# A change to a kernel

A Trainium2 kernel in Tile. Each change is traced through the code before it is run; then its result is given, and at the end why.

## The inputs

From the reference program:

~~~python
D_MODEL = 2048
BATCH = 1
SEQ = 256
DEPTH = 1
N_META = 16
LN_EPS = 1e-5
ALPHA = (2 * DEPTH) ** 0.25
BETA = (8 * DEPTH) ** -0.25
POOL_WINDOWS = (2, 4, 8, 16)
N_POOL_GROUPS = len(POOL_WINDOWS)
POOL_GROUP_DIM = D_MODEL // 8
POOL_WIDTH = N_POOL_GROUPS * POOL_GROUP_DIM
SSD_HEAD_DIM = 64
SSD_WIDTH = 3 * D_MODEL // 2
SSD_HEADS = SSD_WIDTH // SSD_HEAD_DIM
SSD_GROUPS = 8
SSD_STATE = 128
CONV_K = 4
CHUNK = 128
DT_MIN = 0.001
DT_MAX = 0.1
CONV_DIM = SSD_WIDTH + 2 * SSD_GROUPS * SSD_STATE
MIX_WIDTH = POOL_WIDTH + SSD_WIDTH
IN_WIDTH = POOL_WIDTH + SSD_WIDTH + CONV_DIM + SSD_HEADS
PEER_HEADS = 8
PEER_NKEYS = 128
PEER_EXPERTS = PEER_NKEYS * PEER_NKEYS
PEER_TOPK = 16
PEER_QDIM = 256
PEER_BLOCK = 256
kernel_name = "hymba_pool_ssd_peer_deepnorm"
_first_inputs = setup_inputs
_narrow_inputs = setup_inputs
~~~

The reference program's inputs, by name, type and shape:

~~~text
x: float32 [1, 256, 2048]
meta_tokens: float32 [16, 2048]
ln_in_g: float32 [2048]
ln_in_b: float32 [2048]
w_in: float32 [1, 2048, 9264]
pool_w: float32 [1, 4, 256, 256]
pool_scale: float32 [1, 1024]
conv_w: float32 [1, 4, 5120]
conv_b: float32 [1, 5120]
dt_bias: float32 [1, 48]
A_log: float32 [1, 48]
D_skip: float32 [1, 48]
ssd_norm_g: float32 [1, 3072]
w_out: float32 [1, 4096, 2048]
ln1_g: float32 [1, 2048]
ln1_b: float32 [1, 2048]
peer_wq: float32 [1, 2048, 2048]
peer_keys: float32 [1, 2, 128, 128]
peer_u: float32 [1, 16384, 2048]
peer_v: float32 [1, 16384, 2048]
ln2_g: float32 [1, 2048]
ln2_b: float32 [1, 2048]
~~~

## The kernel

This version passes the check below. Parts that the changes do not touch are left out, as marked.

~~~python
import math
from contextlib import ExitStack
import numpy as np
import concourse.bass as bass
import concourse.tile as tile
from concourse import mybir
from concourse.masks import make_identity
from concourse._compat import with_exitstack
F32 = mybir.dt.float32
F32R = mybir.dt.float32r
F16 = mybir.dt.float16
U32 = mybir.dt.uint32
AF = mybir.ActivationFunctionType
ALU = mybir.AluOpType
AX = mybir.AxisListType
PSUM = bass.MemoryType.PSUM
DRAM = bass.MemoryType.DRAM
P = 128
NMETA = 16
NL1 = 3
NLB = 4
NDB = 2
HALF = {1: (64, P - NDB, 52, 12, 39), 0: (0, 64, 53, 13, 40)}
ROW = 257
DB = {h: HALF[h][2] * P for h in HALF}
T = 256
L = NMETA + T
D = 2048
KC = D // P
EPS = 1e-5
ALPHA = 2.0 ** 0.25
NH = 48
NG = 8
RH = 6
NEG = -3.0e38
GSC = 16384.0
# ... lines 37 to 39 left out
def tile_layer(ctx: ExitStack, tc: tile.TileContext, x, meta, pk, pk48, w_in, w_dt, w_pool,
# ... lines 41 to 43 left out
    const = ctx.enter_context(tc.tile_pool(name="const", bufs=1))
    wst = ctx.enter_context(tc.tile_pool(name="wst", bufs=3))
    psp = ctx.enter_context(tc.tile_pool(name="psp", bufs=8, space=PSUM))
    dram = ctx.enter_context(tc.tile_pool(name="dram", bufs=1, space=DRAM))
    def ps_tile(name):
        return psp.tile([P, 512], F32, tag="ps", name=name)
    AHEAD = 3
    RT_TICKS = 3
    W_ORDER = [w_dt[kh] for kh in range(2)]
    W_ORDER += [w_in[j, kh] for j in range(72) for kh in range(2)]
    W_ORDER += [w_out[k * P:(k + 1) * P, dh * 1024:(dh + 1) * 1024] for dh in range(2) for k in range(32)]
    W_ORDER += [wq[j, kh] for j in range(16) for kh in range(2)]
    W_ORDER += [u[b, kh] for b in range(P) for kh in range(2)]
    def slot_blocks(half, end):
        _, _, n, s, e = HALF[half]
        a, ab, b = list(range(s)), list(range(s, e)), list(range(e, n))
        late = b[len(b) - end:]
        rest = a + b[:len(b) - end]
        seq = []
        while ab or rest:
            if ab:
                seq.append((ab.pop(0), (0, 1)))
            if rest:
                k = rest.pop(0)
                seq.append((k, (0,) if k < s else (1,)))
        return [(half, k, tts) for k, tts in seq] + [(half, k, (1,)) for k in late]
    V_BLOCKS = [("d", b, (0, 1)) for b in range(P - NDB, P)] + slot_blocks(1, 0) + slot_blocks(0, NLB)
    LOOP_AT = NDB + HALF[1][2]
    for i, (what, b, _) in enumerate(V_BLOCKS):
        for dh in range(2):
            W_ORDER.append(v[b * P:(b + 1) * P, dh * 1024:(dh + 1) * 1024] if what == "d" else (i, dh))
    issued = []
    used = [0]
    held = {}
    def next_unit():
        while len(issued) < min(used[0] + 1 + AHEAD, len(W_ORDER)):
# ... lines 80 to 84 left out
            else:
                n = src.shape[-1]
                raw = wst.tile([P, 1024], F32, tag="raw", name="raw", bufs=3)
                nc.sync.dma_start(raw[:, :n], src)
            wh = wp.tile([P, 1024], F32R, tag="wh", name="wh", bufs=wb)
            wl = wp.tile([P, 1024], F32R, tag="wl", name="wl", bufs=wb)
# ... lines 91 to 97 left out
    side = []
    def tick(n=1):
        while n and side:
            try:
                next(side[0])
                n -= 1
            except StopIteration:
                side.pop(0)
    def drain():
        tick(1 << 30)
    def split(dh, dl, src):
        act.copy(dh, src)
        dve.tensor_sub(dl, src, dh.bitcast(F32))
    ident = const.tile([P, P], F32, name="ident")
    make_identity(nc, ident)
    mixs = ExitStack()
    mixp = mixs.enter_context(tc.tile_pool(name="mixp", bufs=1))
    pkt = mixp.tile([P, C_END], F32, name="pkt")
    pool.dma_start(pkt, pk)
    pkh = const.tile([NH, 2], F32, name="pkh")
    pool.dma_start(pkh, pk48)
    eps_t = const.tile([P, 1], F32, name="eps_t")
    dve.memset(eps_t, EPS)
    mv_in = const.tile([P, 2, 2], F32, name="mv_in")
    rs_in = const.tile([P, 2], F32, name="rs_in")
    def col(base, i):
        return pkt[:, base + i:base + i + 1]
    def rstd_of(dst, var, n=P, scale=1.0):
        act.activation(dst, var, AF.Sqrt, bias=eps_t[:n], scale=scale)
        dve.reciprocal(dst, dst)
    def split(dh, dl, src):
        act.copy(dh, src)
        dve.tensor_sub(dl, src, dh.bitcast(F32))
    def normed_T(dh, dl, k, ps, n, gbase, bbase, bp):
        full = bp.tile([P, L], F32, tag="full", name="full", bufs=3)
        if k % 2:
            act.activation(full[:, :n], ps[:, :n], AF.Identity, bias=col(bbase, k), scale=col(gbase, k))
            act.copy(dh, full[:, :n])
        else:
            act.activation(dh, ps[:, :n], AF.Identity, bias=col(bbase, k), scale=col(gbase, k))
            dve.tensor_scalar(full[:, :n], ps[:, :n], col(gbase, k), col(bbase, k), ALU.mult, ALU.add)
        dve.tensor_sub(dl, full[:, :n], dh.bitcast(F32))
    mixH = mixp.tile([P, 32, T], F32R, name="mixH")
    mixL = mixp.tile([P, 32, T], F32R, name="mixL")
    front = ExitStack()
    hTp = front.enter_context(tc.tile_pool(name="hTp", bufs=1))
    hTH = hTp.tile([P, KC, L], F32R, name="hTH")
    hTL = hTp.tile([P, KC, L], F32R, name="hTL")
    with tc.tile_pool(name="ln0", bufs=1) as lp:
        xm = lp.tile([NMETA, D], F32, name="xm")
        xmq = lp.tile([NMETA, D], F32, name="xmq")
        xs = [lp.tile([P, D], F32, name=f"x0_{i}") for i in range(2)]
        st = lp.tile([P, 2, 4, 6], F32, name="st")
        sm = lp.tile([NMETA, 4], F32, name="sm")
        nb = lp.tile([P, 2], F32, name="nb")
# ... lines 153 to 158 left out
        act.activation(xmq, xm, AF.Identity, accum_out=sm[:, 0:1])
# ... lines 160 to 186 left out
    sp = front.enter_context(tc.tile_pool(name="ssd", bufs=2, reuse_waits="tile"))
    mask = sp.tile([P, 416], F32, name="mask", bufs=1)
    pool.memset(mask, 1.0)
    for c0, n, base in ((0, 256, 16), (256, 144, 0), (400, 16, 0)):
        pool.affine_select(mask[:, c0:c0 + n], mask[:, c0:c0 + n], [[1, n]], ALU.is_ge, 0.0,
                           base=base, channel_multiplier=-1)
    ones = sp.tile([P, L], F32, name="ones", bufs=1)
    pool.memset(ones, 1.0)
    def mm_unit(ps, xh, xl, kh, m, n, t0=0):
        wh, wl = next_unit()
        for w, xx, first, last in ((wh, xh, kh == 0, False), (wh, xl, False, False), (wl, xh, False, kh == 1)):
            for k in range(8):
                pe.matmul(ps[:m, :n], w[:, k * m:(k + 1) * m], xx[:, kh * 8 + k, t0:],
                          start=first and k == 0, stop=last and k == 7)
    def proj(t0, m=P):
        ps = ps_tile("psj")
        for kh in range(2):
            mm_unit(ps, hTH, hTL, kh, m, L - t0, t0)
            tick()
        return ps
    dtT = sp.tile([NH, L], F32, name="dtT", bufs=1)
    cT = sp.tile([NH, L], F32, name="cT", bufs=1)
    cdt = sp.tile([P, 3, 2, NH], F32, name="cdt", bufs=1)
    cd = dram.tile([NH, L], F32, name="cd")
    STILE = ((0, P), (P, P), (2 * P, NMETA))
    def dt_steps(ps):
        t0, t1, t2, t3 = (sp.tile([NH, L], F32, tag="y", name="dtt", bufs=4) for _ in range(4))
# ... lines 214 to 217 left out
        a = sp.tile([NH, 1], F32, name="a48", bufs=1)
# ... lines 219 to 236 left out
    def dt_nat_steps():
        for i, (s0, n) in enumerate(STILE):
            pt = ps_tile("pt")
            pe.transpose(pt[:n, 0:NH], cT[:, s0:s0 + n], ident[:NH, :NH])
            pe.transpose(pt[:n, NH:2 * NH], dtT[:, s0:s0 + n], ident[:NH, :NH])
            dve.tensor_copy(cdt[:n, i].rearrange("p a b -> p (a b)"), pt[:n, :2 * NH])
            yield
    def pool_in(gi):
        w = 2 << gi
        t0 = (NMETA + 1 - w) // 2 * 2
        m0, n = NMETA - t0, L - t0
        pooled = []
        for cc in range(2):
            ps = proj(t0)
            pt = sp.tile([P, L], F32, tag="acc", name="pp", bufs=3)
# ... lines 252 to 254 left out
            for j in range(gi + 1):
                s2 = sp.tile([P, L], F32, tag="pw", name="pw", bufs=2)
# ... lines 257 to 259 left out
            po = sp.tile([P, T], F32, tag="po", name="po", bufs=4)
# ... lines 261 to 263 left out
    def pool_steps(gi, pooled):
        wp = sp.tile([P, 2, 256], F32, tag="wp", name="wp", bufs=1)
        pool.dma_start(wp, w_pool[gi])
        yield
        for dc in range(2):
# ... lines 269 to 272 left out
            mt = sp.tile([P, T], F32, tag="mt", name="mt")
# ... lines 274 to 276 left out
    def conv(ch, t0, tag, bufs):
        ps = proj(t0)
        n = L - t0
        acc = sp.tile([P, L], F32, tag="acc", name="acc", bufs=3)
        act.activation(acc[:, :n], ps[:, :n], AF.Identity, bias=col(C_CB, ch), scale=col(C_CW, 4 * ch + 3))
        for j in (1, 2, 3):
            dve.scalar_tensor_tensor(acc[:, j:n], ps[:, :n - j], col(C_CW, 4 * ch + 3 - j), acc[:, j:n],
                                     ALU.mult, ALU.add)
        d0 = 0 if t0 == 0 else NMETA - t0
        o = sp.tile([P, n - d0], F32, tag=tag, name=tag, bufs=bufs)
        act.activation(o, acc[:, d0:n], AF.Silu)
        return o
    def group_steps(g, bT, cc, xT, zs):
        clb = sp.tile([P, RH, L], F32, tag="clb", name="clb", bufs=1)
        pool.dma_start(clb, cd[g * RH:(g + 1) * RH, :].partition_broadcast(P))
        ps = ps_tile("pcb")
# ... lines 293 to 295 left out
        cb = sp.tile([P, 416], F32, tag="cb", name="cb")
# ... lines 297 to 300 left out
        for i, (s0, n) in enumerate(STILE):
# ... lines 302 to 304 left out
            xi = sp.tile([n, 3 * P], F32, tag=f"xd{i}", name=f"xd{i}", bufs=2 if i < 2 else 1)
# ... lines 306 to 312 left out
        def decay(j):
            e = sp.tile([P, 2, 400], F32, tag="e", name="e", bufs=2)
            ec = sp.tile([NMETA, 2, 16], F32, tag="ec", name="ec")
# ... lines 316 to 327 left out
        def weigh(j):
            e, ec = es[j]
            dve.tensor_mul(e, e, cb[:, None, :400].to_broadcast([P, 2, 400]))
            dve.tensor_mul(ec, ec, cb[:NMETA, None, 400:].to_broadcast([NMETA, 2, 16]))
# ... lines 332 to 335 left out
        for j in range(3):
# ... lines 337 to 341 left out
            py = ps_tile("py")
# ... lines 343 to 347 left out
            y = sp.tile([P, L], F32, tag="y", name="y", bufs=4)[:, :T]
            dve.scalar_tensor_tensor(y, xT[j][:, NMETA:], col(C_DS, 3 * g + j), py[:, :T], ALU.mult, ALU.add)
            dve.tensor_mul(y, y, zs[j])
            sq = sp.tile([P, T], F32, tag="sq", name="sq")
# ... lines 352 to 361 left out
        rt = sp.tile([P, T], F32, tag="rt", name="rt", bufs=1)
# ... lines 363 to 365 left out
        for j in range(3):
            m = 8 + 3 * g + j
            mt = sp.tile([P, T], F32, tag="mt", name="mt")
# ... lines 369 to 371 left out
    ps = ps_tile("psj")
# ... lines 373 to 379 left out
    for g in range(NG):
# ... lines 381 to 385 left out
        for j in range(3):
            pz = proj(NMETA)
            z = sp.tile([P, T], F32, tag="zs", name="zs", bufs=4)
            act.activation(z, pz[:, :T], AF.Silu)
            zs.append(z)
    h1d = dram.tile([2, P, D], F32, name="h1d")
    def hold(first, n, hp):
        for i in range(first, first + n):
            held[i] = (hp, n)
    def wide_pass(units, lhs, po, body=None, LAST=3):
        def mms(i, cols, ops):
            mh, ml, wh, wl = ops
            for mm, w, first, last in ((mh, wh, i == 0, False), (ml, wh, False, False),
                                       (mh, wl, False, i == len(units) - 1)):
                for tt, n in cols:
                    pe.matmul(po[tt][n], mm[:, tt * P:(tt + 1) * P], w[:, n * 512:(n + 1) * 512],
                              start=first, stop=last)
        late = []
# ... lines 404 to 422 left out
    def w_out_body(i):
        tick()
        if i == 20:
            drain()
            front.close()
            lp = ln1.enter_context(tc.tile_pool(name="ln1", bufs=1, reuse_waits="tile"))
            lnp.append(lp)
            gb = [lp.tile([P, D], F32, tag=f"gb{q}", name=f"gb{q}") for q in range(2)]
            for q in range(2):
                pool.dma_start(gb[q], ln_nat[q:q + 1, :].partition_broadcast(P))
            for tt in range(2):
                h = lp.tile([P, D], F32, tag=f"h{tt}", name=f"h{tt}")
# ... lines 435 to 439 left out
                sts.append(lp.tile([P, 4, 6], F32, name=f"sts{tt}"))
            for q in range(2):
                gb1.append(lp.tile([P, D], F32, tag=f"gb{q}", name=f"g1b{q}"))
# ... lines 443 to 445 left out
    def w_out_body1(i):
        if i == 0:
            h1ps.append(ctx.enter_context(tc.tile_pool(name="h1p", bufs=1, side="right", reuse_waits="tile")))
            h1ps.append(h1ps[0].tile([P, KC, T], F32R, tag="h1H", name="h1H"))
            h1ps.append(h1ps[0].tile([P, KC, T], F32R, tag="h1L", name="h1L"))
            lw = lws.enter_context(tc.tile_pool(name="lw", bufs=1, side="right", reuse_waits="tile"))
            hold(2 + 144 + 64 - NL1, NL1, lw)
    for dh in range(2):
        po = [[ps_tile("pso") for _ in range(2)] for _ in range(2)]
        wp = wide_pass(range(32), lambda k: (mixH[:, k], mixL[:, k]), po, w_out_body if dh == 0 else w_out_body1,
                  LAST=0 if dh == 0 else NL1)
        for tt in range(2):
# ... lines 458 to 465 left out
    h1p, h1H, h1L = h1ps
    mv = lp.tile([P, 2, 2], F32, name="mv1")
    rs = lp.tile([P, 2], F32, name="rs1")
    nb1 = lp.tile([P, 2], F32, name="nb1")
    for tt in range(2):
# ... lines 471 to 482 left out
        ps = ps_tile("pst1")
        for tt in range(2):
            pe.transpose(ps[:, tt * P:(tt + 1) * P], hs[tt][:, k * P:(k + 1) * P], ident)
        normed_T(h1H[:, k], h1L[:, k], k, ps, T, C_L1G, C_L1B, lp)
    a_half = [None, None]
    def nat_steps():
        for tt in range(2):
            pool.tensor_mul(hs[tt], hs[tt], gb1[0])
            yield
            pool.tensor_add(hs[tt], hs[tt], gb1[1])
            pool.dma_start(h1d[tt], hs[tt])
            yield
    def u_block(b):
        ps = ps_tile("psu")
        for kh in range(2):
            mm_unit(ps, h1H, h1L, kh, P, T)
        if b < 64:
            act.activation(a_half[0][:, b, :T], ps[:, :T], AF.Gelu)
        else:
            act.activation(ps[:, :T], ps[:, :T], AF.Gelu)
            g = a_half[1][:, b - 64, :T]
            dve.tensor_mul(g if b < P - NDB else a_dense[:, b - (P - NDB)], g, ps[:, :T])
    acd = {h: dram.tile([DB[h] + 64 * P, ROW], F32, name=f"acd{h}") for h in HALF}
    counts = [None, None]
    pos = [None, None]
    bounds = [None, None]
    def number(half):
        pool.iota(a_half[half].bitcast(U32)[:, :, T], [[P, 64]], base=half * 64 * P, channel_multiplier=1)
    def slot_steps(half):
        lo, hi, nblk, s, e = HALF[half]
        n = hi - lo
        cnt = counts[half][:, :2 * 64].rearrange("p (t i) -> p t i", i=64)[:, :, :n]
        f = ohp.tile([P, 2, 64], F32, tag="o1", name="f", bufs=2)[:, :, :n]
        m = ohp.tile([P, 3, 64], F32, tag="o2", name="m", bufs=2)[:, :, :n]
        cs = ohp.tile([P, 3, 64], F32, tag="o2", name="cs", bufs=2)[:, :, :n]
        den = ohp.tile([P, 64], F32, tag="o1", name="den", bufs=2)[:, :n]
        sm = slp.tile([P, 16], F32, tag="sm", name="slsm")
        ones_s = ohp.tile([P, P], F16, tag="oe", name="ones_s", bufs=2)
        tri = ohp.tile([P, P], F16, tag="oe", name="tri", bufs=2)
        pool.memset(ones_s, 1.0)
        pool.affine_select(tri, ones_s, [[1, P]], ALU.is_ge, 0.0, base=-1, channel_multiplier=-1)
        pool.iota(den, [[P, n]], base=DB[half], channel_multiplier=1, allow_small_or_imprecise_dtypes=True)
        dve.tensor_scalar(f, cnt, 1.0, None, ALU.min)
        dve.tensor_mul(m[:, 1], f[:, 0], f[:, 1])
        dve.tensor_sub(m[:, 0], f[:, 0], m[:, 1])
        dve.tensor_sub(m[:, 2], f[:, 1], m[:, 1])
        for c in range(3):
            dve.tensor_tensor_scan(cs[:, c], ones_s[:, :n], m[:, c], 0.0, ALU.mult, ALU.add)
        tot = slp.tile([P, 4], F16, tag="tot", name="tot")
        dve.tensor_copy(tot[:, 0:3], cs[:, :, n - 1])
        yield
        ps = ps_tile("psl")
        pe.matmul(ps[:, 0:3], tri, tot[:, 0:3], start=True, stop=True)
        pe.matmul(ps[:, 4:7], ones_s, tot[:, 0:3], start=True, stop=True)
        dve.tensor_copy(sm[:, 3:6], ps[:, 4:7])
        dve.tensor_add(sm[:, 4:5], sm[:, 4:5], sm[:, 3:4])
        dve.tensor_add(sm[:, 5:6], sm[:, 5:6], sm[:, 4:5])
        dve.tensor_scalar(sm[:, 8:11], ps[:, 0:3], 1.0, None, ALU.subtract)
        dve.tensor_add(sm[:, 9:11], sm[:, 9:11], sm[:, 3:5])
        dve.tensor_scalar(sm[:, 12:13], sm[:, 3:4], float(s * P), None, ALU.is_ge)
        for c, most in ((4, e), (5, nblk)):
            dve.scalar_tensor_tensor(sm[:, 12:13], sm[:, c:c + 1], float(most * P), sm[:, 12:13],
                                     ALU.is_le, ALU.mult)
        fits = sm[:, 12:13]
        bd = const.tile([1, 1], mybir.dt.int32, name=f"bound{half}")
        dve.tensor_scalar(bd, fits[0:1], float(-n), float(n), ALU.mult, ALU.add)
        bounds[half] = bd
        yield
        for c in range(3):
            dve.scalar_tensor_tensor(cs[:, c], cs[:, c], sm[:, 8 + c:9 + c], m[:, c], ALU.add, ALU.mult)
            if c:
                dve.tensor_add(cs[:, 0], cs[:, 0], cs[:, c])
                dve.tensor_add(m[:, 0], m[:, 0], m[:, c])
        dve.tensor_scalar(m[:, 0], m[:, 0], fits, None, ALU.mult)
        dve.tensor_sub(cs[:, 0], cs[:, 0], den)
        dve.tensor_mul(cs[:, 0], cs[:, 0], m[:, 0])
        dve.tensor_add(cs[:, 0], cs[:, 0], den)
        po = slp.tile([P, 64], U32, name=f"pos{half}", bufs=1)
        dve.tensor_copy(po[:, :n], cs[:, 0])
        pos[half] = po
        yield
    def scatter(half, b):
        i = pool.indirect_dma_start(
            out=acd[half][:, :], out_offset=bass.IndirectOffsetOnAxis(ap=pos[half][:, b:b + 1], axis=0),
            in_=a_half[half][:, b, :], in_offset=None)
        i = getattr(i, "ins", i)
        if b:
            tc.declare_no_dep(i, group=f"rows{half}", reason="rows of their own")
        tc.add_to_no_dep_group(f"rows{half}", i)
    def zero_steps():
        z = rp.tile([P, ROW], F32, name="zero")
        pool.memset(z, 0.0)
        yield
        per = 7
        for h in HALF:
            for k in range(0, DB[h] // P, per):
                n = min(per, DB[h] // P - k)
                pool.dma_start(acd[h][k * P:(k + n) * P, :].rearrange("(r p) c -> p r c", p=P),
                               z[:, None, :].to_broadcast([P, n, ROW]))
                yield
    def gate_steps(half):
        io = iota[:, half * 64:(half + 1) * 64]
        pg = None
        ohs = []
        for t0 in range(0, T + 4, 4):
            if t0 < T:
                o2 = ohp.tile([P, 4, P], F16, tag="o2", name="o2", bufs=2)
                oe = ohp.tile([P, 4, 64], F16, tag="oe", name="oe", bufs=2)
                o1 = ohp.tile([P, 4, 2, 64], F16, tag="o1", name="o1", bufs=2)
                i1, i2 = (it[:, t0:t0 + 4].unsqueeze(2) for it in iT)
                dve.tensor_tensor(o2, iota[:, None, :].to_broadcast([P, 4, P]), i2.to_broadcast([P, 4, P]),
                                  ALU.is_equal)
                dve.tensor_tensor(oe, io[:, None, :].to_broadcast([P, 4, 64]), i1.to_broadcast([P, 4, 64]),
                                  ALU.is_equal)
                (pool if half else dve).tensor_mul(o1, oe.unsqueeze(2).to_broadcast([P, 4, 2, 64]),
                               gT[:, t0:t0 + 4, :].unsqueeze(3).to_broadcast([P, 4, 2, 64]))
                ohs.append((o2, o1, oe))
            if t0 >= 4:
                o2, o1, oe = ohs.pop(0)
                s = t0 - 4
                if s == 0:
                    counts[half] = ps_tile("pcnt")
                if s % 8 == 0:
                    pg = ps_tile("pg")
                for j in range(4):
                    t = s + j
                    c = t // P * 64
                    pe.matmul(counts[half][:, c:c + 64], o2[:, j], oe[:, j], start=t % P == 0,
                              stop=t % P == P - 1)
                for j in range(4):
                    c = (s % 8 + j) * 64
                    for q in range(2):
                        pe.matmul(pg[:, c:c + 64], o2[:, j], o1[:, j, q], start=q == 0, stop=q == 1)
                if s % 8 == 4:
                    av = a_half[half][:, :, s - 4:s + 4].rearrange("p i t -> p t i")
                    pv = pg.rearrange("p (t i) -> p t i", i=64)
                    if half == 0:
                        dve.scalar_tensor_tensor(av, pv, 1.0 / GSC, av, ALU.mult, ALU.mult)
                    else:
                        act.activation(av, pv, AF.Copy, scale=1.0 / GSC)
            yield
    rps = ExitStack()
    ap1s = ExitStack()
    rp = rps.enter_context(tc.tile_pool(name="route", bufs=1, side="right", reuse_waits="tile"))
    kt = rp.tile([P, 2, P], F32, name="kt")
    pool.dma_start(kt, keys)
    qT = rp.tile([P, 16, T], F32, name="qT")
    r_i = [rp.tile([P, 2, P], F32, name=f"ri{i}") for i in range(2)]
    r_c = rp.tile([P, 2, P], F32, name="rc")
    iota = const.tile([P, P], F16, name="iota")
    pool.iota(iota, [[1, P]], base=0, channel_multiplier=0, allow_small_or_imprecise_dtypes=True)
    def route_steps(h):
        for tt in range(2):
            sc = rp.tile([P, 2, P], F32, tag="sc", name="sc", bufs=2)
# ... lines 637 to 642 left out
            vv = rp.tile([P, 2, 16], F32, tag="vv", name="vv", bufs=2)
            ii = rp.tile([P, 2, 16], U32, tag="ii", name="ii", bufs=2)
            fi = rp.tile([P, 2, 16], F32, tag="fi", name="fi", bufs=2)
            for i in range(2):
                wk = rp.tile([P, P], F32, tag="wk", name="wk", bufs=2)
# ... lines 648 to 654 left out
            cand = rp.tile([P, 16, 16], F32, tag="cand", name="cand", bufs=2)
# ... lines 656 to 658 left out
            cw = rp.tile([P, 256], F32, tag="cw", name="cw", bufs=1)
            ci = rp.tile([P, 16], U32, tag="ci", name="ci", bufs=2)
# ... lines 661 to 668 left out
            for i in range(2):
                pi = rp.tile([P, 16], U32, tag="pi", name="pi", bufs=2)
                pf = rp.tile([P, 16], F32, tag="pf", name="pf", bufs=2)
# ... lines 672 to 676 left out
                eq = rp.tile([P, 16, 16], F32, tag="eq", name="eq", bufs=2)
# ... lines 678 to 682 left out
    def softmax_steps():
        for tt in range(2):
            c3 = r_c[:, tt].rearrange("p (h k) -> p h k", k=16)
            mx = rp.tile([P, 8], F32, tag="mx", name="mx")
# ... lines 687 to 689 left out
            sm = rp.tile([P, 8], F32, tag="sm", name="sm")
# ... lines 691 to 700 left out
            gs = rp.tile([P, P], F32, tag="gs", name="gs")
# ... lines 702 to 706 left out
        ps = ps_tile("psq1")
# ... lines 708 to 719 left out
    ohp = ctx.enter_context(tc.tile_pool(name="ohp", bufs=3))
    slp = ctx.enter_context(tc.tile_pool(name="slots", bufs=1))
    a_dense = slp.tile([P, NDB, T], F32, name="a_dense")
    ap0s = ExitStack()
    ap0 = ap0s.enter_context(tc.tile_pool(name="ap0", bufs=1, reuse_waits="tile"))
    a_half[0] = ap0.tile([P, 64, ROW], F32, name="a0")
    number(0)
    iT = [ohp.tile([P, T], F16, name=f"iT{i}", bufs=1) for i in range(2)]
    gT = ohp.tile([P, T, 2], F16, name="gT", bufs=1)
    for b in range(64):
        u_block(b)
        if a_half[1] is None:
            tick(RT_TICKS)
            if not side:
                rps.close()
                ap1 = ap1s.enter_context(tc.tile_pool(name="ap1", bufs=1, side="right", reuse_waits="tile"))
                a_half[1] = ap1.tile([P, 64, ROW], F32, name="a1")
                number(1)
                side.append(gate_steps(1))
                side.append(slot_steps(1))
        else:
            tick(2)
    drain()
    side.append(gate_steps(0))
    for b in range(64, 128):
        u_block(b)
        if b < P - NDB:
            scatter(1, b - 64)
        tick()
    drain()
    side.append(slot_steps(0))
    drain()
    rrt = h1p.tile([P, 2, D], F32, tag="h1H", name="rr")
    rr = [rrt[:, tt] for tt in range(2)]
    v_scr = h1p.tile([P, 16, T], F32R, tag="h1L", name="v_scr")
    st2 = [ohp.tile([P, 4, 6], F32, name=f"st2{tt}", bufs=1) for tt in range(2)]
    for tt in range(2):
        pool.dma_start(rr[tt], h1d[tt])
    ap1s.close()
    vp = ctx.enter_context(tc.tile_pool(name="vp", bufs=1, side="right", reuse_waits="tile"))
    GA = 3
    got = {}
    acs = {}
    next_got = [NDB]
    def gathered(i):
        while next_got[0] < min(i + 1 + GA, len(V_BLOCKS)):
            k = next_got[0]
            if k >= LOOP_AT and not loop_near[0]:
                break
            half, blk, _ = V_BLOCKS[k]
            r0 = blk * P
            ac = vp.tile([P, ROW], F32, tag="ac", name="ac", bufs=GA + 5)
            nc.sync.dma_start(ac, acd[half][r0:r0 + P, :])
            raw = vp.tile([P, D], F32, tag="rawv", name="rawv", bufs=GA)
            pool.indirect_dma_start(
                out=raw, out_offset=None, in_=v[:, :],
                in_offset=bass.IndirectOffsetOnAxis(ap=ac.bitcast(U32)[:, T:T + 1], axis=0))
            acs[k], got[k] = ac, raw
            next_got[0] += 1
        return got[i]
    loop_near = [False]
    a_n = [0]
    def a_split(i):
        what, b, tts = V_BLOCKS[i]
        s = 2 * (a_n[0] % 8)
        a_n[0] += 1
        ah, al = v_scr[:, s], v_scr[:, s + 1]
        c = slice(tts[0] * P, (tts[-1] + 1) * P)
        src = a_dense[:, b - (P - NDB)] if what == "d" else acs[i]
        split(ah[:, c], al[:, c], src[:, c])
        return ah, al
    po = [[ps_tile("psv") for _ in range(4)] for _ in range(2)]
    begun = [0, 0]
    LATE = len(V_BLOCKS) - NLB
    def v_mms(tt, ns, dh, ops, last=False):
        ah, al, wh, wl = ops
        for mm, w, first, end in ((ah, wh, not begun[tt] & 1 << dh, False), (al, wh, False, False),
                                  (ah, wl, False, last)):
            for n in ns:
                c = (n - 2 * dh) * 512
                pe.matmul(po[tt][n], mm[:, tt * P:(tt + 1) * P], w[:, c:c + 512], start=first, stop=end)
        begun[tt] |= 1 << dh
    gb2 = []
    def v_dense():
        for half in (1, 0):
            first, last = HALF[half][:2]
            n = nc.values_load(bounds[half], min_val=0, max_val=last - first)
            with tc.For_i(0, n, 1) as i:
                ac = vp.tile([P, T], F32, tag="acl", name="acl")
                nc.sync.dma_start(ac, acd[half][bass.ds(i * P + DB[half], P), :T])
                ah, al = v_scr[:, 0], v_scr[:, 1]
                split(ah, al, ac)
                for dh in range(2):
                    raw = vp.tile([P, 1024], F32, tag="rawl", name="rawl")
                    wh = vp.tile([P, 1024], F32R, tag="whl", name="whl")
                    wl = vp.tile([P, 1024], F32R, tag="wll", name="wll")
                    nc.sync.dma_start(raw, v[bass.ds(i * P + first * P, P), dh * 1024:(dh + 1) * 1024])
                    split(wh, wl, raw)
                    for tt in range(2):
                        v_mms(tt, (2 * dh, 2 * dh + 1), dh, (ah, al, wh, wl))
    def add_in(tt, n):
        cs = slice(n * 512, (n + 1) * 512)
        dve.scalar_tensor_tensor(rr[tt][:, cs], rr[tt][:, cs], ALPHA, po[tt][n], ALU.mult, ALU.add)
        dve.bn_stats(st2[tt][:, n], rr[tt][:, cs])
    def norm_out(tt):
        mv = ohp.tile([P, 2], F32, name=f"mv2{tt}", bufs=1)
        rs = ohp.tile([P, 1], F32, name=f"rs2{tt}", bufs=1)
        dve.bn_aggr(mv, st2[tt])
        rstd_of(rs, mv[:, 1:2])
        nb = ohp.tile([P, 1], F32, name=f"nb2{tt}", bufs=1)
        dve.tensor_scalar(nb, mv[:, 0:1], rs, -1.0, ALU.mult, ALU.mult)
        for c in (3, 0, 1, 2):
            cs = slice(c * 512, (c + 1) * 512)
            if c == 3 or tt == 0:
                act.activation(rr[tt][:, cs], rr[tt][:, cs], AF.Identity, bias=nb, scale=rs)
                pool.tensor_mul(rr[tt][:, cs], rr[tt][:, cs], gb2[0][:, cs])
                pool.tensor_add(rr[tt][:, cs], rr[tt][:, cs], gb2[1][:, cs])
            else:
                dve.scalar_tensor_tensor(rr[tt][:, cs], rr[tt][:, cs], mv[:, 0:1], gb2[0][:, cs],
                                         ALU.subtract, ALU.mult)
                dve.scalar_tensor_tensor(rr[tt][:, cs], rr[tt][:, cs], rs, gb2[1][:, cs], ALU.mult, ALU.add)
            (act if c == 1 else nc.sync).dma_start(out[tt * P:(tt + 1) * P, cs], rr[tt][:, cs])
    late = []
    n_sc = 0
    last_a = max(i for i, (_, _, tts) in enumerate(V_BLOCKS) if 0 in tts)
    for i, (what, b, tts) in enumerate(V_BLOCKS):
        if i == LOOP_AT - 6:
            loop_near[0] = True
        if i == LOOP_AT:
            v_dense()
        if i == LOOP_AT + 2:
            ap0s.close()
            vl = ctx.enter_context(tc.tile_pool(name="vl", bufs=1, reuse_waits="tile"))
            hold(len(W_ORDER) - 2 * NLB, 2 * NLB, vl)
            for q in range(2):
                g2 = vl.tile([P, D], F32, name=f"g2{q}")
                pool.dma_start(g2, ln_nat[4 + q:5 + q, :].partition_broadcast(P))
                gb2.append(g2)
        ah, al = a_split(i) if what == "d" else (None, None)
        for dh in range(2):
# ... lines 860 to 863 left out
            if i < LATE:
                for tt in tts:
                    v_mms(tt, (2 * dh, 2 * dh + 1), dh, ops, tt == 0 and i == last_a)
            else:
                late.append((i, dh, ops))
        while n_sc < min(64, (i + 1) * 2):
            scatter(0, n_sc)
            n_sc += 1
# ... lines 872 to 876 left out
        for i, dh, ops in late:
# ... lines 878 to 893 left out
    def tiles(w, m):
        n = w.shape[1] // m
        return np.ascontiguousarray(w.reshape(2, 8, P, n, m).transpose(3, 0, 2, 1, 4).reshape(n, 2, P, 8 * m))
# ... lines 897 to 903 left out
        axis=1))
# ... lines 905 to 913 left out
_ORDER = ("x", "meta", "pk", "pk48", "w_in", "w_dt", "w_pool", "w_out", "wq", "keys", "u", "v", "ln_nat")
def kernel(**inputs):
# ... lines 916 to 920 left out
    args = [nc.dram_tensor(f"in_{n}", arrays[n].shape, mybir.dt.from_np(arrays[n].dtype), kind="ExternalInput").ap()
            for n in _ORDER]
    out = nc.dram_tensor("out", (T, D), F32, kind="ExternalOutput").ap()
# ... lines 924 to 928 left out
~~~

## The check

Each version is built for the chip and then run in the instruction-level simulator with its race detector on. The run must end, and the outputs must be finite and agree with the reference within bounds. A version can fail by a data race, a semaphore race, a deadlock, NaN or inf, wrong values, a read of memory that it has not written, or a refusal by the build. The simulator fills memory that was never written with NaN and refuses most reads of bytes that still belong to an earlier tile. Tile gives a tile its slot at its first write; tiles of one tag take their slots in the order in which the code first writes them, while other ready work may be reordered; a deadlock over slots is found when the kernel is built.

## Change 1, to the kernel above

~~~diff
--- before.py
+++ after.py
@@ -21,8 +21,13 @@
 NLB = 4
 NDB = 2
 HALF = {1: (64, P - NDB, 52, 12, 39), 0: (0, 64, 53, 13, 40)}
+TRIPS = 24
 ROW = 257
-DB = {h: HALF[h][2] * P for h in HALF}
+def rows_of(half):
+    lo, hi, n, s, e = HALF[half]
+    mid = TRIPS - (hi - lo - e)
+    end = TRIPS - (hi - lo - n + s + mid)
+    return hi - lo - s, mid, hi - lo + mid, end
 T = 256
 L = NMETA + T
 D = 2048
@@ -54,21 +59,18 @@
     W_ORDER += [w_out[k * P:(k + 1) * P, dh * 1024:(dh + 1) * 1024] for dh in range(2) for k in range(32)]
     W_ORDER += [wq[j, kh] for j in range(16) for kh in range(2)]
     W_ORDER += [u[b, kh] for b in range(P) for kh in range(2)]
-    def slot_blocks(half, end):
+    def slots_of(half):
         _, _, n, s, e = HALF[half]
-        a, ab, b = list(range(s)), list(range(s, e)), list(range(e, n))
-        late = b[len(b) - end:]
-        rest = a + b[:len(b) - end]
-        seq = []
-        while ab or rest:
-            if ab:
-                seq.append((ab.pop(0), (0, 1)))
-            if rest:
-                k = rest.pop(0)
-                seq.append((k, (0,) if k < s else (1,)))
-        return [(half, k, tts) for k, tts in seq] + [(half, k, (1,)) for k in late]
-    V_BLOCKS = [("d", b, (0, 1)) for b in range(P - NDB, P)] + slot_blocks(1, 0) + slot_blocks(0, NLB)
-    LOOP_AT = NDB + HALF[1][2]
+        _, _, top, _ = rows_of(half)
+        return ([(half, k, (0, 1)) for k in range(e - s)], [(half, k, (0,)) for k in range(top - s, top)],
+                [(half, k, (1,)) for k in range(e - s, n - s)])
+    def mixed(*lists):
+        at = [((k + 0.5) / len(one), w, one[k]) for w, one in enumerate(lists) for k in range(len(one))]
+        return [b for _, _, b in sorted(at, key=lambda z: z[:2])]
+    both, a_only, b_only = zip(slots_of(1), slots_of(0))
+    V_BLOCKS = [("d", b, (0, 1)) for b in range(P - NDB, P)] + mixed(both[0], a_only[0], b_only[0][:8])
+    LOOP_AT = len(V_BLOCKS)
+    V_BLOCKS += mixed(both[1], a_only[1], b_only[0][8:] + b_only[1][:-7]) + b_only[1][-7:]
     for i, (what, b, _) in enumerate(V_BLOCKS):
         for dh in range(2):
             W_ORDER.append(v[b * P:(b + 1) * P, dh * 1024:(dh + 1) * 1024] if what == "d" else (i, dh))
@@ -502,61 +504,73 @@
             act.activation(ps[:, :T], ps[:, :T], AF.Gelu)
             g = a_half[1][:, b - 64, :T]
             dve.tensor_mul(g if b < P - NDB else a_dense[:, b - (P - NDB)], g, ps[:, :T])
-    acd = {h: dram.tile([DB[h] + 64 * P, ROW], F32, name=f"acd{h}") for h in HALF}
-    counts = [None, None]
+    acd = {h: dram.tile([sum(rows_of(h)[2:]) * P, ROW], F32, name=f"acd{h}") for h in HALF}
     pos = [None, None]
-    bounds = [None, None]
+    n_sc = [0, 0]
+    flags = [None, None]
+    fit = [None, None]
+    bound = []
     def number(half):
         pool.iota(a_half[half].bitcast(U32)[:, :, T], [[P, 64]], base=half * 64 * P, channel_multiplier=1)
+    def flag_steps(half):
+        flags[half] = slp.tile([P, 2, 64], F32, tag="flags", name="flags")
+        for b in range(0, HALF[half][1] - HALF[half][0], 4):
+            ps = ps_tile("psf")
+            for i in range(b, min(b + 4, HALF[half][1] - HALF[half][0])):
+                for tt in range(2):
+                    act.activation(ps[:, :P], a_half[half][:, i, tt * P:(tt + 1) * P], AF.Abs,
+                                   accum_out=flags[half][:, tt, i:i + 1])
+            yield
     def slot_steps(half):
         lo, hi, nblk, s, e = HALF[half]
         n = hi - lo
-        cnt = counts[half][:, :2 * 64].rearrange("p (t i) -> p t i", i=64)[:, :, :n]
         f = ohp.tile([P, 2, 64], F32, tag="o1", name="f", bufs=2)[:, :, :n]
-        m = ohp.tile([P, 3, 64], F32, tag="o2", name="m", bufs=2)[:, :, :n]
-        cs = ohp.tile([P, 3, 64], F32, tag="o2", name="cs", bufs=2)[:, :, :n]
-        den = ohp.tile([P, 64], F32, tag="o1", name="den", bufs=2)[:, :n]
+        m = ohp.tile([P, 4, 64], F32, tag="o2", name="m", bufs=2)[:, :, :n]
+        cs = ohp.tile([P, 4, 64], F32, tag="o2", name="cs", bufs=2)[:, :, :n]
+        neg = ohp.tile([P, 64], F32, tag="o1", name="neg", bufs=2)[:, :n]
         sm = slp.tile([P, 16], F32, tag="sm", name="slsm")
         ones_s = ohp.tile([P, P], F16, tag="oe", name="ones_s", bufs=2)
         tri = ohp.tile([P, P], F16, tag="oe", name="tri", bufs=2)
         pool.memset(ones_s, 1.0)
         pool.affine_select(tri, ones_s, [[1, P]], ALU.is_ge, 0.0, base=-1, channel_multiplier=-1)
-        pool.iota(den, [[P, n]], base=DB[half], channel_multiplier=1, allow_small_or_imprecise_dtypes=True)
-        dve.tensor_scalar(f, cnt, 1.0, None, ALU.min)
+        dve.tensor_scalar(f, flags[half][:, :, :n], 0.0, None, ALU.is_gt)
+        yield
         dve.tensor_mul(m[:, 1], f[:, 0], f[:, 1])
         dve.tensor_sub(m[:, 0], f[:, 0], m[:, 1])
         dve.tensor_sub(m[:, 2], f[:, 1], m[:, 1])
-        for c in range(3):
+        dve.tensor_tensor(m[:, 3], f[:, 0], f[:, 1], ALU.max)
+        dve.tensor_scalar(m[:, 3], m[:, 3], -1.0, 1.0, ALU.mult, ALU.add)
+        for c in range(4):
             dve.tensor_tensor_scan(cs[:, c], ones_s[:, :n], m[:, c], 0.0, ALU.mult, ALU.add)
         tot = slp.tile([P, 4], F16, tag="tot", name="tot")
-        dve.tensor_copy(tot[:, 0:3], cs[:, :, n - 1])
+        dve.tensor_copy(tot, cs[:, :, n - 1])
         yield
         ps = ps_tile("psl")
-        pe.matmul(ps[:, 0:3], tri, tot[:, 0:3], start=True, stop=True)
-        pe.matmul(ps[:, 4:7], ones_s, tot[:, 0:3], start=True, stop=True)
-        dve.tensor_copy(sm[:, 3:6], ps[:, 4:7])
-        dve.tensor_add(sm[:, 4:5], sm[:, 4:5], sm[:, 3:4])
-        dve.tensor_add(sm[:, 5:6], sm[:, 5:6], sm[:, 4:5])
-        dve.tensor_scalar(sm[:, 8:11], ps[:, 0:3], 1.0, None, ALU.subtract)
-        dve.tensor_add(sm[:, 9:11], sm[:, 9:11], sm[:, 3:5])
-        dve.tensor_scalar(sm[:, 12:13], sm[:, 3:4], float(s * P), None, ALU.is_ge)
-        for c, most in ((4, e), (5, nblk)):
-            dve.scalar_tensor_tensor(sm[:, 12:13], sm[:, c:c + 1], float(most * P), sm[:, 12:13],
-                                     ALU.is_le, ALU.mult)
-        fits = sm[:, 12:13]
-        bd = const.tile([1, 1], mybir.dt.int32, name=f"bound{half}")
-        dve.tensor_scalar(bd, fits[0:1], float(-n), float(n), ALU.mult, ALU.add)
-        bounds[half] = bd
-        yield
-        for c in range(3):
+        pe.matmul(ps[:, 0:4], tri, tot, start=True, stop=True)
+        pe.matmul(ps[:, 4:8], ones_s, tot, start=True, stop=True)
+        dve.tensor_copy(sm[:, 4:7], ps[:, 4:7])
+        dve.tensor_scalar(sm[:, 8:12], ps[:, 0:4], 1.0, None, ALU.subtract)
+        for c in (4, 5):
+            dve.tensor_add(sm[:, c + 1:c + 2], sm[:, c + 1:c + 2], sm[:, c:c + 1])
+        dve.tensor_add(sm[:, 9:12], sm[:, 9:12], sm[:, 4:7])
+        fits = const.tile([P, 1], F32, name=f"fits{half}")
+        dve.tensor_scalar(fits, sm[:, 4:5], float(s * P), None, ALU.is_ge)
+        for c, most in ((5, e), (6, nblk)):
+            dve.scalar_tensor_tensor(fits, sm[:, c:c + 1], float(most * P), fits, ALU.is_le, ALU.mult)
+        fit[half] = fits
+        if fit[0] is not None and fit[1] is not None:
+            bd = const.tile([1, 1], mybir.dt.int32, name="bound")
+            dve.tensor_mul(fits, fit[0], fit[1])
+            dve.tensor_scalar(bd, fits[0:1], float(-TRIPS), float(TRIPS), ALU.mult, ALU.add)
+            bound.append(bd)
+        yield
+        for c in range(4):
             dve.scalar_tensor_tensor(cs[:, c], cs[:, c], sm[:, 8 + c:9 + c], m[:, c], ALU.add, ALU.mult)
             if c:
                 dve.tensor_add(cs[:, 0], cs[:, 0], cs[:, c])
-                dve.tensor_add(m[:, 0], m[:, 0], m[:, c])
-        dve.tensor_scalar(m[:, 0], m[:, 0], fits, None, ALU.mult)
-        dve.tensor_sub(cs[:, 0], cs[:, 0], den)
-        dve.tensor_mul(cs[:, 0], cs[:, 0], m[:, 0])
-        dve.tensor_add(cs[:, 0], cs[:, 0], den)
+        dve.tensor_scalar(cs[:, 0], cs[:, 0], float(-s * P), None, ALU.add)
+        dve.tensor_scalar(neg, cs[:, 0], 0.0, float(rows_of(half)[2] * P), ALU.is_lt, ALU.mult)
+        dve.tensor_add(cs[:, 0], cs[:, 0], neg)
         po = slp.tile([P, 64], U32, name=f"pos{half}", bufs=1)
         dve.tensor_copy(po[:, :n], cs[:, 0])
         pos[half] = po
@@ -569,17 +583,19 @@
         if b:
             tc.declare_no_dep(i, group=f"rows{half}", reason="rows of their own")
         tc.add_to_no_dep_group(f"rows{half}", i)
+    def scatter_steps(half):
+        for b in range(HALF[half][1] - HALF[half][0]):
+            scatter(half, b)
+            yield
     def zero_steps():
         z = rp.tile([P, ROW], F32, name="zero")
         pool.memset(z, 0.0)
         yield
-        per = 7
         for h in HALF:
-            for k in range(0, DB[h] // P, per):
-                n = min(per, DB[h] // P - k)
-                pool.dma_start(acd[h][k * P:(k + n) * P, :].rearrange("(r p) c -> p r c", p=P),
-                               z[:, None, :].to_broadcast([P, n, ROW]))
-                yield
+            none, mid, top, end = rows_of(h)
+            for k in [*range(none, none + mid), *range(top, top + end)]:
+                pool.dma_start(acd[h][k * P:(k + 1) * P, :], z)
+        yield
     def gate_steps(half):
         io = iota[:, half * 64:(half + 1) * 64]
         pg = None
@@ -594,21 +610,14 @@
                                   ALU.is_equal)
                 dve.tensor_tensor(oe, io[:, None, :].to_broadcast([P, 4, 64]), i1.to_broadcast([P, 4, 64]),
                                   ALU.is_equal)
-                (pool if half else dve).tensor_mul(o1, oe.unsqueeze(2).to_broadcast([P, 4, 2, 64]),
-                               gT[:, t0:t0 + 4, :].unsqueeze(3).to_broadcast([P, 4, 2, 64]))
-                ohs.append((o2, o1, oe))
+                pool.tensor_mul(o1, oe.unsqueeze(2).to_broadcast([P, 4, 2, 64]),
+                                gT[:, t0:t0 + 4, :].unsqueeze(3).to_broadcast([P, 4, 2, 64]))
+                ohs.append((o2, o1))
             if t0 >= 4:
-                o2, o1, oe = ohs.pop(0)
+                o2, o1 = ohs.pop(0)
                 s = t0 - 4
-                if s == 0:
-                    counts[half] = ps_tile("pcnt")
                 if s % 8 == 0:
                     pg = ps_tile("pg")
-                for j in range(4):
-                    t = s + j
-                    c = t // P * 64
-                    pe.matmul(counts[half][:, c:c + 64], o2[:, j], oe[:, j], start=t % P == 0,
-                              stop=t % P == P - 1)
                 for j in range(4):
                     c = (s % 8 + j) * 64
                     for q in range(2):
@@ -726,6 +735,7 @@
     number(0)
     iT = [ohp.tile([P, T], F16, name=f"iT{i}", bufs=1) for i in range(2)]
     gT = ohp.tile([P, T, 2], F16, name="gT", bufs=1)
+    GATE_STEPS = T // 4 + 1
     for b in range(64):
         u_block(b)
         if a_half[1] is None:
@@ -736,48 +746,63 @@
                 a_half[1] = ap1.tile([P, 64, ROW], F32, name="a1")
                 number(1)
                 side.append(gate_steps(1))
-                side.append(slot_steps(1))
+                left = GATE_STEPS
         else:
-            tick(2)
+            n = -(-left // max(62 - b, 1))
+            tick(n)
+            left -= n
     drain()
     side.append(gate_steps(0))
+    side.append(flag_steps(0))
+    side.append(slot_steps(0))
+    ranks = [flag_steps(1), slot_steps(1)]
     for b in range(64, 128):
         u_block(b)
-        if b < P - NDB:
-            scatter(1, b - 64)
-        tick()
-    drain()
-    side.append(slot_steps(0))
-    drain()
+        if pos[1] is None:
+            while ranks and next(ranks[0], ranks) is ranks:
+                ranks.pop(0)
+        else:
+            for k in range(n_sc[1], min(n_sc[1] + 2, b - 64, P - NDB - 64)):
+                scatter(1, k)
+                n_sc[1] += 1
+        if pos[0] is None:
+            tick(2 if b % 3 == 1 or flags[0] is not None else 1)
+            if pos[0] is not None:
+                side.append(scatter_steps(0))
+        else:
+            tick(3)
+    if pos[0] is None:
+        drain()
+        side.append(scatter_steps(0))
+    for k in range(n_sc[1], P - NDB - 64):
+        scatter(1, k)
     rrt = h1p.tile([P, 2, D], F32, tag="h1H", name="rr")
     rr = [rrt[:, tt] for tt in range(2)]
     v_scr = h1p.tile([P, 16, T], F32R, tag="h1L", name="v_scr")
-    st2 = [ohp.tile([P, 4, 6], F32, name=f"st2{tt}", bufs=1) for tt in range(2)]
     for tt in range(2):
         pool.dma_start(rr[tt], h1d[tt])
     ap1s.close()
     vp = ctx.enter_context(tc.tile_pool(name="vp", bufs=1, side="right", reuse_waits="tile"))
+    st2 = [vp.tile([P, 4, 6], F32, name=f"st2{tt}", bufs=1) for tt in range(2)]
     GA = 3
     got = {}
     acs = {}
     next_got = [NDB]
     def gathered(i):
-        while next_got[0] < min(i + 1 + GA, len(V_BLOCKS)):
+        while next_got[0] < min(i + 1 + GA, near[0]):
             k = next_got[0]
-            if k >= LOOP_AT and not loop_near[0]:
-                break
             half, blk, _ = V_BLOCKS[k]
-            r0 = blk * P
-            ac = vp.tile([P, ROW], F32, tag="ac", name="ac", bufs=GA + 5)
-            nc.sync.dma_start(ac, acd[half][r0:r0 + P, :])
-            raw = vp.tile([P, D], F32, tag="rawv", name="rawv", bufs=GA)
-            pool.indirect_dma_start(
-                out=raw, out_offset=None, in_=v[:, :],
-                in_offset=bass.IndirectOffsetOnAxis(ap=ac.bitcast(U32)[:, T:T + 1], axis=0))
-            acs[k], got[k] = ac, raw
+            got[k], acs[k] = rows(acd[half][blk * P:(blk + 1) * P, :], "rawv", "ac", GA, GA + 4)
             next_got[0] += 1
         return got[i]
-    loop_near = [False]
+    def rows(src, rtag, atag, rb, ab):
+        ac = vp.tile([P, ROW], F32, tag=atag, name="ac", bufs=ab)
+        nc.sync.dma_start(ac, src)
+        raw = vp.tile([P, D], F32, tag=rtag, name=rtag, bufs=rb)
+        pool.indirect_dma_start(out=raw, out_offset=None, in_=v[:, :],
+                                in_offset=bass.IndirectOffsetOnAxis(ap=ac.bitcast(U32)[:, T:T + 1], axis=0))
+        return raw, ac
+    near = [len(V_BLOCKS)]
     a_n = [0]
     def a_split(i):
         what, b, tts = V_BLOCKS[i]
@@ -800,33 +825,30 @@
                 pe.matmul(po[tt][n], mm[:, tt * P:(tt + 1) * P], w[:, c:c + 512], start=first, stop=end)
         begun[tt] |= 1 << dh
     gb2 = []
-    def v_dense():
-        for half in (1, 0):
-            first, last = HALF[half][:2]
-            n = nc.values_load(bounds[half], min_val=0, max_val=last - first)
-            with tc.For_i(0, n, 1) as i:
-                ac = vp.tile([P, T], F32, tag="acl", name="acl")
-                nc.sync.dma_start(ac, acd[half][bass.ds(i * P + DB[half], P), :T])
-                ah, al = v_scr[:, 0], v_scr[:, 1]
-                split(ah, al, ac)
-                for dh in range(2):
-                    raw = vp.tile([P, 1024], F32, tag="rawl", name="rawl")
-                    wh = vp.tile([P, 1024], F32R, tag="whl", name="whl")
-                    wl = vp.tile([P, 1024], F32R, tag="wll", name="wll")
-                    nc.sync.dma_start(raw, v[bass.ds(i * P + first * P, P), dh * 1024:(dh + 1) * 1024])
-                    split(wh, wl, raw)
-                    for tt in range(2):
-                        v_mms(tt, (2 * dh, 2 * dh + 1), dh, (ah, al, wh, wl))
+    def v_rest():
+        n = nc.values_load(bound[0], min_val=0, max_val=TRIPS)
+        with tc.For_i(0, n, 1) as i:
+            for half in (1, 0):
+                _, _, nblk, s, e = HALF[half]
+                for tt, first in ((0, e - s), (1, nblk - s)):
+                    raw, ac = rows(acd[half][bass.ds(i * P + first * P, P), :], "rawl", "acl", 1, 1)
+                    ah, al = (v_scr[:, 2 * tt + q, tt * P:(tt + 1) * P] for q in range(2))
+                    split(ah, al, ac[:, tt * P:(tt + 1) * P])
+                    for dh in range(2):
+                        wh = vp.tile([P, 1024], F32R, tag="whl", name="whl")
+                        wl = vp.tile([P, 1024], F32R, tag="wll", name="wll")
+                        split(wh, wl, raw[:, dh * 1024:(dh + 1) * 1024])
+                        v_mms(tt, (2 * dh, 2 * dh + 1), dh, (v_scr[:, 2 * tt], v_scr[:, 2 * tt + 1], wh, wl))
     def add_in(tt, n):
         cs = slice(n * 512, (n + 1) * 512)
         dve.scalar_tensor_tensor(rr[tt][:, cs], rr[tt][:, cs], ALPHA, po[tt][n], ALU.mult, ALU.add)
         dve.bn_stats(st2[tt][:, n], rr[tt][:, cs])
     def norm_out(tt):
-        mv = ohp.tile([P, 2], F32, name=f"mv2{tt}", bufs=1)
-        rs = ohp.tile([P, 1], F32, name=f"rs2{tt}", bufs=1)
+        mv = vp.tile([P, 2], F32, name=f"mv2{tt}", bufs=1)
+        rs = vp.tile([P, 1], F32, name=f"rs2{tt}", bufs=1)
         dve.bn_aggr(mv, st2[tt])
         rstd_of(rs, mv[:, 1:2])
-        nb = ohp.tile([P, 1], F32, name=f"nb2{tt}", bufs=1)
+        nb = vp.tile([P, 1], F32, name=f"nb2{tt}", bufs=1)
         dve.tensor_scalar(nb, mv[:, 0:1], rs, -1.0, ALU.mult, ALU.mult)
         for c in (3, 0, 1, 2):
             cs = slice(c * 512, (c + 1) * 512)
@@ -838,15 +860,15 @@
                 dve.scalar_tensor_tensor(rr[tt][:, cs], rr[tt][:, cs], mv[:, 0:1], gb2[0][:, cs],
                                          ALU.subtract, ALU.mult)
                 dve.scalar_tensor_tensor(rr[tt][:, cs], rr[tt][:, cs], rs, gb2[1][:, cs], ALU.mult, ALU.add)
-            (act if c == 1 else nc.sync).dma_start(out[tt * P:(tt + 1) * P, cs], rr[tt][:, cs])
+            (act if c == 1 and tt else nc.sync).dma_start(out[tt * P:(tt + 1) * P, cs], rr[tt][:, cs])
     late = []
-    n_sc = 0
     last_a = max(i for i, (_, _, tts) in enumerate(V_BLOCKS) if 0 in tts)
     for i, (what, b, tts) in enumerate(V_BLOCKS):
-        if i == LOOP_AT - 6:
-            loop_near[0] = True
+        if i == LOOP_AT - 2:
+            near[0] = LOOP_AT + 2
         if i == LOOP_AT:
-            v_dense()
+            v_rest()
+            near[0] = len(V_BLOCKS)
         if i == LOOP_AT + 2:
             ap0s.close()
             vl = ctx.enter_context(tc.tile_pool(name="vl", bufs=1, reuse_waits="tile"))
@@ -866,9 +888,7 @@
                     v_mms(tt, (2 * dh, 2 * dh + 1), dh, ops, tt == 0 and i == last_a)
             else:
                 late.append((i, dh, ops))
-        while n_sc < min(64, (i + 1) * 2):
-            scatter(0, n_sc)
-            n_sc += 1
+        tick(3)
         if i == last_a:
             for n in range(4):
                 add_in(0, n)
~~~

### Trace

**Step 1. Inventory, in diff order.**
- `TRIPS`, `rows_of`: block layout of `acd`; `DB` is gone.
- `slots_of`, `mixed`, `V_BLOCKS`, `LOOP_AT`: order of the v blocks.
- `acd` sizes; `counts` and `bounds` replaced by `flags`, `fit`, `bound`; `n_sc` becomes a list.
- `flag_steps`: ScalarE reads `a_half`, writes a PSUM scratch and `flags` (pool `slp`, tag "flags").
- `slot_steps`: four classes, one more `yield`, tiles on `ohp` tags "o1", "o2", "oe".
- `scatter_steps`, `zero_steps`: rows of `acd`.
- `gate_steps`: count matmuls removed; `ohs` holds `(o2, o1)`; the multiply is always on GpSimd.
- The u loops: `slot_steps(1)` leaves the side list and goes to `ranks`, stepped beside `gate_steps(0)`.
- `st2`, `mv`, `rs`, `nb` move to `vp`; `rows`, `near`, `v_rest`, output queue, `tick(3)`.

**Step 2. Layout numbers.** Half 1 is (64, 126, 52, 12, 39). `mid` = 24 − (62 − 39) = 1, `end` = 24 − (10 + 12 + 1) = 1, so `rows_of` gives (50, 1, 63, 1) and 64 blocks. Positions run from 0 to 62·128 − 1, less 12·128; negatives gain 63·128, so the first 12 blocks land in 51..62 and the rest in 0..49. Blocks 50 and 63 are zeroed. For half 0 the result is (51, 0, 64, 0): 51..63 and 0..50, nothing to zero. Every block has a writer.

**Step 3. Does the loop cover what the static blocks miss?** Half 1, tt 0: static 0..26 and 51..62, loop 27..50. tt 1: static 0..39, loop 40..63. Half 0 has 0..26 and 51..63 with loop 27..50, then 0..39 with loop 40..63. Each token half sees each block once. Zeroed rows carry index 0, which is a legal gather row.

**Step 4. Does `flag_steps(1)` read values too early?** At b=64 it reads columns 0..3, while `u_block(64)` has multiplied only column 0. Columns 1..3 hold the gates written by `act.activation(av, pv, AF.Copy, scale=1.0 / GSC)`. A zero gate makes a zero product, so a flag taken from gates can only mark extra rows. All the bytes are written. The question closes on values.

**Step 5. The "flags" tag has one slot for two halves.** `slot_steps(1)` reads it for the last time in `dve.tensor_scalar(f, flags[half][:, :, :n], ...)`. `flag_steps(0)` starts only once 65 gate steps are done, near b=112. The order is safe if that read comes earlier; step 6 dates it.

**Step 6. Timetable of `ranks`.** `range(0, 62, 4)` has 16 trips, one per b, at b=64..79. At b=80 the exhausted generator returns the default `ranks`, is popped, and `slot_steps(1)` runs to its first yield. The second part runs at b=81, the third at b=82, the fourth at b=83. Side ticks in b=64..79: two at b%3==1 (64, 67, 70, 73, 76, 79), one otherwise, 22 in all. So `gate_steps(0)` has done 22 of 65 steps, and at b=80 it runs its 23rd (t0=88). The two generators therefore interleave, and both use "o1", "o2" and "oe" with `bufs=2`.

**Step 7. Writes to "oe" in code order.** At b=79 a gate step writes `oe_prev`, whose last reader is the `o1` multiply of the same step. At b=80 the slot step writes `ones_s` and `tri`: both slots. Then `tick` runs gate step A, which writes `oe_A`. Being third, `oe_A` must wait until `ones_s` or `tri` is released. Their last readers are `pe.matmul(ps[:, 0:4], tri, tot, ...)` and `pe.matmul(ps[:, 4:8], ones_s, tot, ...)`, emitted at b=82. Those need `tot`, copied from `cs[:, :, n - 1]`, so `oe_A` needs `cs` first.

**Step 8. Writes to "o2" in code order.** At b=79 `o2_prev`; at b=80 `o2_A` (step A writes `o2` before `oe`); at b=81 `m`, then `cs`, since the new `yield` after `f` puts their first writes after step A. `o2_A` takes the slot freed by the step before `o2_prev`. `m` takes the slot of `o2_prev`, freed by step A's matmuls, which use `o2_prev` and `o1_prev`, both ready. `cs` then needs the slot of `o2_A`; `m` itself cannot yield its slot, because the scans and the later `dve.scalar_tensor_tensor(cs[:, c], ...)` read it.

**Step 9. When is `o2_A` released?** Its readers are `pe.matmul(pg[:, c:c + 64], o2[:, j], o1[:, j, q], ...)` in gate step B, emitted at b=81 after `cs`. Step B's operands include `o1_A`, from `pool.tensor_mul(o1, oe.unsqueeze(2)...)`, which reads `oe_A`. The chain is then: `cs` waits for `o2_A`'s slot; that waits for step B's matmuls; these wait for `o1_A`; that waits for `oe_A`; that waits for `ones_s` or `tri`; those wait for the psl matmuls, hence `tot`, hence `cs`. This is a ring.

**Step 10. Can reordering open it?** First writes within a tag keep code order: `ones_s`, `tri`, `oe_A`, and `o2_A`, `m`, `cs`. Letting other ready work pass ahead changes neither slot count, and every other link is a data dependence. In the previous code `slot_steps(1)` followed `gate_steps(1)` on the same side list and `slot_steps(0)` ran after a `drain()`, so no gate tile was outstanding then.

**Step 11. Remaining places.** `pos0` and `pos1` have separate names, as do the `bound0` and `bound1` of the earlier code, both live at once in a one-slot pool. From b=84, `scatter(1, k)` keeps k < b − 64, behind its `u_block`. Half 0 gets `pos[0]` near b=122, 15 scatters by b=127 and three per v block after that, finishing by i=16; its first gather is issued at i=46, since `LOOP_AT` is 49. `v_rest` splits only the tt columns that its matmuls read. The SBUF total cannot be formed because `_layout` and other parts are left out; `rawl` grows by 4 KiB. GpSimd's added multiply reads SBUF only, which the Trainium skill's GPSIMD page allows.

**Step 12. Weighing.** The slot ring of steps 7 to 9 needs no particular timing and should be found while slots are assigned, before simulation. A space refusal is possible but unsupported by the printed lines. The forecast is a deadlock over the "o2" and "oe" slots at b=80..82.

Verdict before the run: it deadlocks (chance of passing: 4 in 100).

### Result

The version deadlocked.

~~~text
DeadlockException: Deadlock detected!
Tile rr_19879 (needed by I-19881, InstDMACopy from kernel.py::783) is waiting for a slot of tag 'h1H' of pool 'h1p' (bufs=1); all of that tag's slots are held by h1H_6836.
Tile oe_15821 (needed by I-15824, InstTensorTensor from kernel.py::611) is waiting for a slot of tag 'oe' (without tag= or offset=, a tile's tag is its name) of pool 'ohp' (bufs=2); all of that tag's slots are held by ones_s_15815, tri_15816.
Tile cs_15812 (needed by I-15903, InstTensorScalarPtr from kernel.py::544) is waiting for a slot of tag 'o2' of pool 'ohp' (bufs=2); all of that tag's slots are held by m_15811, o2_15820.
Tile wh_15927 (needed by I-15929, InstTensorCopy from kernel.py::93) is waiting for a slot of tag 'wh' (without tag= or offset=, a tile's tag is its name) of pool 'wst' (bufs=3); all of that tag's slots are held by wh_15780, wh_15838, wh_15868.
Tile raw_16060 (needed by I-16061, InstDMACopy from kernel.py::90) is waiting for a slot of tag 'raw' (without tag= or offset=, a tile's tag is its name) of pool 'wst' (bufs=3); all of that tag's slots are held by raw_15925, raw_15955, raw_16030.
If the tiles on a line above must be live at the same time, raise bufs= for their tag or give some of them another tag.
  line 944, in kernel: with _tile.TileContext(nc) as tc:
~~~

## Trying a fix

Steps 6 to 9 found it: `oe_15821` is `oe_A` behind `ones_s_15815` and `tri_15816`; `cs_15812` waits behind `m_15811` and `o2_15820`, which is `o2_A`. The repair must stop `ranks` from interleaving `slot_steps(1)` with `gate_steps(0)`; queue order needs no extra SBUF.

~~~diff
--- before.py
+++ after.py
@@ -753,19 +753,17 @@
             left -= n
     drain()
+    side.append(flag_steps(1))
+    side.append(slot_steps(1))
     side.append(gate_steps(0))
     side.append(flag_steps(0))
     side.append(slot_steps(0))
-    ranks = [flag_steps(1), slot_steps(1)]
     for b in range(64, 128):
         u_block(b)
-        if pos[1] is None:
-            while ranks and next(ranks[0], ranks) is ranks:
-                ranks.pop(0)
-        else:
+        if pos[1] is not None:
             for k in range(n_sc[1], min(n_sc[1] + 2, b - 64, P - NDB - 64)):
                 scatter(1, k)
                 n_sc[1] += 1
         if pos[0] is None:
-            tick(2 if b % 3 == 1 or flags[0] is not None else 1)
+            tick(2)
             if pos[0] is not None:
                 side.append(scatter_steps(0))
~~~

One queue finishes `slot_steps(1)` before `gate_steps(0)` first writes "oe", "o2" or "o1", so no slot waits on later gate matmuls. It needs 16 + 4 + 65 + 16 + 4 = 105 ticks; two per block set `pos[0]` near b=116. Half 1 scatters begin at b=74 and still trail their `u_block`. No tile grows. The main risk is a fault in the loop, the new row layout or the SBUF total that the deadlock hid. Chance of passing: 72 in 100.

The patched version passed the check.

The run confirms the ring and the queue order as its cure, for the check; the patched version was not run on a chip. The patch cures the fault. The try says that the repair must stop the interleaving, which is too strong: the message also offers a larger `bufs=` or other tags, and neither was tried. The patch gives up the interleaving, in the code, of half 1's ranking with `gate_steps(0)`, whose first step moves from b=64 to b=74. The flags taken from `a_half`, the row layout and `v_rest` stay. The uniform `tick(2)` was not tested alone, so its need is not proven.

## Why change 1 failed

The rule that decides the case is that first writes within one tag keep code order, so a tile can wait for a release that itself, through other tiles, needs the waiting tile. It comes from the check as stated; the message itself does not state it, but gives the waiting tiles and the holders of their slots.

Before the change, the order of the side list and a `drain()` left no gate tile outstanding while the ranking tiles were in use.

On a chip. The build stops while the instructions are being ordered, so no program exists and nothing reaches a chip.

The trace in hindsight. The forecast was right. Step 9 decided it, on the counts of steps 6 to 8, which recount: 22 gate steps by b=79, then t0=88.

A slip, in step 8: `o2_A` "takes the slot freed by the step before `o2_prev`". That slot is freed by the matmuls of the very step at b=79 that writes `o2_prev`, since each step writes a tile before popping the previous one. The ring does not depend on it.

Step 3 says that each token half sees each block once. For half 1, tt 0 never sees block 63: its static blocks are 0..26 and 51..62, and its loop blocks are 27..50. That block holds only zeros, so nothing is lost. The figure i=46 in step 11 rests on left-out lines of `next_unit`, which works `AHEAD` of the block in use, so the first gather of half 0 may be issued somewhat earlier.

The result settles step 10's doubt about reordering: none opened the ring. The space total of step 11 rested on left-out parts; the patched version, which makes the same tiles, was not refused for space.

To carry over. When a change interleaves two generators that share pool tags, list the first writes of each tag in code order, and for a tile that finds all of its tag's slots held, follow the release of each holder: if every one of these chains, through the same tag or another, leads back to the waiting tile, the build finds a deadlock.
